# A change to a kernel

A Trainium2 kernel in Tile for eight cores. Each change is traced through the code before it is run; then its result is given, and at the end why.

## The inputs

From the reference program:

~~~python
D_MODEL = 2048
BATCH = 1
SEQ = 256
DEPTH = 2
GRID_W = 64
CTX_LEN = 256
HEAD_DIM = 128
A_Q_HEADS = 8
A_KV_HEADS = 2
B_Q_HEADS = 8
B_KV_HEADS = 2
WINDOW = 128
ATTN_BLOCK = 128
ROPE_THETA = 10000.0
AXIS_DIM = HEAD_DIM // 2
Q_WIDTH = (A_Q_HEADS + B_Q_HEADS) * HEAD_DIM
KV_WIDTH = (A_KV_HEADS + B_KV_HEADS) * HEAD_DIM
ATTN_IN_WIDTH = Q_WIDTH + 2 * KV_WIDTH
HYENA_ORDER = 2
HYENA_IN_WIDTH = (HYENA_ORDER + 1) * D_MODEL
SHORT_CONV = 3
FILTER_EMB = 33
FILTER_HIDDEN = 64
DECAY_TARGET = 1e-2
FAST_DECAY_PCT = 0.3
SLOW_DECAY_PCT = 1.5
MAX_DECAY = math.log(DECAY_TARGET) / FAST_DECAY_PCT
MIN_DECAY = math.log(DECAY_TARGET) / SLOW_DECAY_PCT
D_FF = 4 * D_MODEL
N_MOD = 6
N_ATTN_LAYERS = (DEPTH + 1) // 2
N_HYENA_LAYERS = DEPTH // 2
EPS = 1e-6
kernel_name = 'hybrid_swa_axial_hyena_dit_block'
~~~

The reference program's inputs, by name, type and shape, before any split over the cores:

~~~text
x: bfloat16 [1, 256, 2048]
c: bfloat16 [1, 2048]
ctx: bfloat16 [1, 256, 2048]
c_ctx: bfloat16 [2048]
mod_w: bfloat16 [2, 2048, 12288]
mod_b: bfloat16 [2, 12288]
norm_mix_g: bfloat16 [2, 2048]
norm_mlp_g: bfloat16 [2, 2048]
attn_w_in: bfloat16 [1, 2048, 3072]
attn_w_out: bfloat16 [1, 2048, 2048]
attn_sink: bfloat16 [1, 8]
attn_q_norm: bfloat16 [1, 128]
attn_k_norm: bfloat16 [1, 128]
hy_w_in: bfloat16 [1, 2048, 6144]
hy_b_in: bfloat16 [1, 6144]
hy_conv_w: bfloat16 [1, 3, 6144]
hy_conv_b: bfloat16 [1, 6144]
hy_f_w1: bfloat16 [1, 33, 64]
hy_f_b1: bfloat16 [1, 64]
hy_f_freq1: bfloat16 [1, 64]
hy_f_w2: bfloat16 [1, 64, 64]
hy_f_b2: bfloat16 [1, 64]
hy_f_freq2: bfloat16 [1, 64]
hy_f_w3: bfloat16 [1, 64, 4096]
hy_skip: bfloat16 [1, 2, 2048]
hy_w_out: bfloat16 [1, 2048, 2048]
hy_b_out: bfloat16 [1, 2048]
mlp_w1: bfloat16 [2, 2048, 8192]
mlp_w2: bfloat16 [2, 8192, 2048]
final_g: bfloat16 [2048]
~~~

## The kernel

This version passes the check below. Parts that the changes do not touch are left out, as marked.

~~~python
import contextlib
import math
import ml_dtypes
import numpy as np
import concourse.bass as bass
from concourse import mybir
BF = mybir.dt.bfloat16
F32 = mybir.dt.float32
HF = mybir.dt.float16
ALU = mybir.AluOpType
ACTF = mybir.ActivationFunctionType
AX = mybir.AxisListType
# ... lines 13 to 31 left out
def _hf(a):
    return np.ascontiguousarray(np.asarray(a, np.float32)).astype(np.float16)
def _tables():
    t = {}
    i = np.arange(128)
    per = np.zeros((8, 128, 258), np.float32)
    m0 = np.where(i[None, :] <= i[:, None], 0.0, NEG)
    m1 = np.where(i[:, None] <= i[None, :], 0.0, NEG)
    for r in range(8):
        f = 1.0 if r >= 4 else 0.0
        if r < 4:
            per[r, :, 0:128] = m0
            per[r, :, 128:256] = m1
        per[r, :, 256] = f
        per[r, :, 257] = 1.0 - f
    t["per"] = _bf(per)
    tok = np.arange(256, dtype=np.float32)
    row, col = np.floor(tok / 64), tok % 64
    inv = (10000.0 ** (-np.arange(0, 64, 2, dtype=np.float32) / 64)).astype(np.float32)
    ar, ac = row[:, None] * inv[None], col[:, None] * inv[None]
# ... lines 52 to 58 stand in the diff
    fw = np.concatenate([np.cos(ph), np.sin(ph)], 1)
    t["fw"] = _hf(fw.reshape(2, 128, 384).transpose(1, 0, 2))
    ph = om[:, None] * (n[None] + 128)
    iv = np.concatenate([np.cos(ph), np.sin(ph)], 0) / 192
    t["iv"] = _hf(iv.reshape(4, 96, 256).transpose(1, 0, 2))
    lt = np.linspace(0.0, 1.0, 256).astype(np.float32)[:, None]
    w = (2.0 * np.pi * np.arange(256, dtype=np.float32)[:, None] / 256).astype(np.float32)
    fr = np.linspace(1e-4, 15, 16).astype(np.float32)[None]
    feats = np.concatenate([lt, np.cos(fr * w), -np.sin(fr * w)], 1)
# ... lines 68 to 75 left out
def kernel(tc, ins, outs):
    nc = tc.nc
    V, S, G, PE = nc.vector, nc.scalar, nc.gpsimd, nc.tensor
    tb = {k: nc.inline_tensor(v, name="tb_" + k) for k, v in _tables().items()}
    pid = nc.partition_id()
    kvid = pid // 2
    with contextlib.ExitStack() as es:
        cp = es.enter_context(tc.sbuf_pool(name="const", bufs=1))
# ... lines 84 to 105 stand in the diff
            t = wtile([128, a, b])
            wload(t[:], src3)
            return t
        def psum(tag, shape):
            return ps.tile(list(shape), F32, name=tag, tag=tag, bufs={"acc": 4, "mm": 2, "sm": 2}[tag])
        _n = [0]
        def tmp(shape, dt, tag, bufs=2):
            _n[0] += 1
            return wk.tile(list(shape), dt, name=f"{tag}_{_n[0]}", tag=tag, bufs=bufs)
        def mod_w_chunks(l, j):
            src = ins["mod_w"][l, :, bass.ds(pid * 256 + j * 2048, 256)].rearrange("(p k) c -> p k c", k=16)
            return [wchunk(src[:, h * 8 : h * 8 + 8, :], 8, 256) for h in range(2)]
        def half_chunks(ap):
            v = ap.rearrange("(r h p) c -> h p r c", h=2, p=128)
            return [wchunk(v[h], 8, 256) for h in range(2)]
        def w1_chunks(l):
            v = ins["mlp_w1"][l].rearrange("(r h p) c -> h p r c", h=2, p=128)
            return [[wchunk(v[h, :, 2 * i : 2 * i + 2, :], 2, 1024) for i in range(4)] for h in range(2)]
        def w2_chunks(l):
# ... lines 125 to 131 stand in the diff
        prow = cp.tile([64, 256], BF, name="prow")
        V.memset(prow[:], 0.0)
        def six(ap, n):
            return ap.rearrange("(j c) -> j c", j=n)
        S.dma_start(out=prow[0:6, :], in_=six(ins["mod_b"][0, :], 6)[:, bass.ds(pid * 256, 256)])
# ... lines 137 to 150 stand in the diff
            t = wtile([128, 8, 2, 128])
            for q in range(2):
                src = wi[:, bass.ds(kvid * 128 + 2048 + q * 512, 128)]
# ... lines 154 to 180 stand in the diff
        V.memset(onesb[:], 1.0)
        mhalf = cp.tile([128, 4], F32, name="mhalf")
        V.memset(mhalf[:], -0.5)
        def rsqrt(out, ss, scale):
            n = out.shape[-1]
            a = tmp([128, 4], F32, "rsq_a")
            V.tensor_scalar(a[:, 0:n], ss, scale, EPS, op0=ALU.mult, op1=ALU.add)
            G.tensor_tensor(out, a[:, 0:n], mhalf[:, 0:n], op=ALU.pow)
# ... lines 189 to 194 left out
        prmT = cp.tile([128, 2, 64], F32, name="prmT")
# ... lines 196 to 201 left out
        def do_mod(l, j, n=1):
# ... lines 203 to 214 left out
            bias = prmT[:, :, l * 6 + j : l * 6 + j + 1]
            if n == 2:
                bias = bias.to_broadcast([128, 2, 2])
            V.tensor_tensor(m[:, :, 0:n], pm[:, :, 0:n], bias, op=ALU.add)
            mods[l, j] = m
        def exchange(dst, src, pattern, kind, stream):
            with tc.collective(replica_groups=RG, shared_outs=[dst[:]], sems=1, stream=stream) as cc:
# ... lines 222 to 231 stand in the diff
        e0 = cp.tile([128, 2, 2, 2], F32, name="e0")
        t1 = tmp([128, 2, 2], F32, "t1")
        V.tensor_scalar(t1[:], mods[0, 1][:], 1.0, None, op0=ALU.add)
        V.tensor_tensor(e0[:, 0], t1[:], prmT[:, :, 12:13].to_broadcast([128, 2, 2]), op=ALU.mult)
        V.tensor_copy(e0[:, 1], mods[0, 0][:])
        e0r = cp.tile([128, 8, 8], F32, name="e0r")
# ... lines 238 to 254 stand in the diff
        G.tensor_scalar(nf[:], ff[:, 0:1], -NEG, 0.0, op0=ALU.mult, op1=ALU.add)
        G.tensor_scalar(nf1[:], ff[:, 1:2], -1.0, 0.0, op0=ALU.mult, op1=ALU.add)
        G.tensor_scalar(nsink[:], snk[:], nf1[:, 0:1], nf[:, 0:1], op0=ALU.mult, op1=ALU.add)
# ... lines 258 to 283 stand in the diff
                hT[s, h] = wtile([128, 8, 256], HF)
            for h in range(2):
                for r in range(8):
                    c = (r * 2 + h) * 128
                    pt = psum("mm" if r % 2 else "sm", (128, 256))
                    for t in range(2):
                        PE.matmul(
# ... lines 291 to 308 left out
        def sqsum(out, in_):
            j = tmp([128, 128], BF, "sqj")
            S.activation(j[:], in_, ACTF.Square, accum_out=out)
        def rblend(out, ss):
            rsqrt(out, ss, 1.0 / 128)
            V.tensor_scalar(out, out, ff[:, 0:1], ff[:, 1:2], op0=ALU.mult, op1=ALU.add)
        make_h(1)
        for t in range(2):
            pt = psum("acc", (128, 256))
            kv_mm(pt[:], 1, t)
            kss = tmp([128, 1], F32, "kss")
            sqsum(kss[:], pt[:, 0:128])
            S.activation(vv[:, 2 + t, :], pt[:, 128:256], ACTF.Copy)
# ... lines 322 to 328 stand in the diff
        make_h(0)
        nrq, rqs = {}, {}
        for t in range(2):
            pt = psum("acc", (128, 4, 2, 2, 32))
            pf = pt[:].rearrange("p h a b c -> p h (a b c)")
            kv_mm(pf[:, 2:4, :].rearrange("p h d -> p (h d)"), 0, t)
            for h in range(2):
                for r in range(8):
                    PE.matmul(
                        pf[:, 0:2, :].rearrange("p h d -> p (h d)"),
                        hT[0, h][:, r, t * 128 : t * 128 + 128],
                        wq[h][:, r, :],
# ... lines 341 to 425 stand in the diff
            for t in range(2):
                PE.matmul(
                    pt[:, t * 128 : t * 128 + 128], xown[:, t, h * 128 : h * 128 + 128], ident[:], start=True, stop=True
# ... lines 429 to 438 stand in the diff
            a = cp.tile([128, 2, 1], F32, name=f"A{l}{j}")
            V.tensor_scalar(a[:], mods[l, j][:, :, 0:1], 1.0, None, op0=ALU.add)
            V.tensor_tensor(a[:], a[:], prmT[:, :, gcol : gcol + 1], op=ALU.mult)
            return a
        def send_shift(l, j):
            snd = cp.tile([128, 2], BF, name=f"shs{l}{j}")
            V.tensor_copy(snd[:], mods[l, j][:, :, 0])
            rv = cp.tile([128, 8, 2], BF, name=f"shr{l}{j}")
            gather(rv, snd[:], f"sh{l}{j}")
            return rv
        class XSend:
            def __init__(self, i, A):
                self.i, self.A = i, A
                self.rv = [None, None]
                self.sq = tmp([128, 2, 256], BF, "xsq")
            def half(self, h, pt, g):
                V.scalar_tensor_tensor(xT[:, h, :], pt, g[:, h, 0:1], xT[:, h, :], op0=ALU.mult, op1=ALU.add)
                snd = tmp([128, 256], BF, "xsnd")
# ... lines 457 to 463 stand in the diff
                    for h in range(2):
                        PE.matmul(
                            pss[:, t : t + 1],
                            self.sq[:, h, t * 128 : t * 128 + 128],
                            onesb[:],
# ... lines 469 to 480 left out
                for t in range(2):
                    rb = tmp([128, 128], F32, "rbb")
# ... lines 483 to 486 left out
        def out_proj(w, rv, g, xs):
            pts = [psum("mm", (128, 256)) for _ in range(2)]
# ... lines 489 to 514 left out
        def bc2(rsb):
            return rsb[:].unsqueeze(1).to_broadcast([128, 2, 256])
        def proj(accs, w_of, n_tiles, rv, hs):
            for n in range(n_tiles):
                for r in range(8):
                    PE.matmul(
                        accs[n // 2][:, n % 2, :],
                        w_of(hs, r, n),
                        rv[hs][:, r, :],
                        start=(n % 2 == 0 and hs == 0 and r == 0),
                        stop=(hs == 1 and r == 7),
                    )
        def mlp_up(w1, xs, shr, l):
# ... lines 528 to 542 stand in the diff
                    S.activation(u[:, n % 2], t[:, n % 2], ACTF.Relu, bias=b1[:, n : n + 1])
                eng = V if q == 3 else G
                eng.tensor_tensor(hid[:, 2 * q : 2 * q + 2, :], u[:], u[:], op=ALU.mult)
            return hid
        def mlp_down(w2, hid, i, after_first):
            res = []
            def reduce(rv):
                pt = psum("sm", (128, 256))
# ... lines 551 to 553 left out
            for h in range(2):
                snd = tmp([128, 8, 256], BF, "ysnd")
                for q in range(4):
                    pt = psum("mm", (128, 2, 256))
# ... lines 558 to 561 left out
                    if q % 2:
                        V.tensor_copy(snd[:, 2 * q : 2 * q + 2, :], pt[:])
                    else:
                        S.activation(snd[:, 2 * q : 2 * q + 2, :], pt[:], ACTF.Copy)
                    if h == 1 and q == 2:
                        after_first(lambda: reduce(res[0]))
                rv = recv(i, h)
                exchange(rv, snd[:], "R p S f -> S p R f", "rearrange", f"e{i}{h}")
# ... lines 570 to 580 stand in the diff
        hv = ins["hy_w_in"][0]
        hw = {}
        for j in (2, 0, 1):
            hw[j] = half_chunks(hv[:, bass.ds(pid * 256 + j * 2048, 256)])
        hid = mlp_up(w1, xs, sh03, 0)
# ... lines 586 to 589 left out
        xs = XSend(4, Acol(1, 13, 1))
        red1 = mlp_down(w2, hid, 3, lambda red: xs.half(0, red()[:], mods[0, 5]))
        JS = (2, 0, 1)
        def hw_of(hs, r, n):
            return hw[JS[n // 2]][hs][:, r, (n % 2) * 128 : (n % 2) * 128 + 128]
        accs = [psum("acc", (128, 2, 256)) for _ in range(3)]
        proj(accs, hw_of, 6, xs.rv, 0)
        xs.half(1, red1()[:], mods[0, 5])
# ... lines 598 to 694 stand in the diff
        w1 = w1_chunks(1)
# ... lines 696 to 726 stand in the diff
            for n in (2 * q, 2 * q + 1):
                for r in range(8):
                    PE.matmul(accs[q][:, n % 2, :], hw_of(1, r, n), xs.rv[1][:, r, :], start=False, stop=(r == 7 and n % 2 == 1))
        class Conv:
            def __init__(self, z, o, h, gate):
                self.z, self.o, self.h, self.gate = z, o, h, gate
            def fwd(self):
                z, o, h = self.z, self.o, self.h
                p1 = psum("sm", (128, 2, 128))
# ... lines 736 to 738 left out
                V.tensor_copy(zt[:], p1[:])
                p2 = psum("mm", (96, 4, 128))
                for g in range(4):
                    for t in range(2):
                        PE.matmul(p2[:, g, :], fw[:, t, g * 96 : g * 96 + 96], zt[:, t, :], start=(t == 0), stop=(t == 1))
                X = tmp([96, 4, 128], BF, "X")
                S.activation(X[:], p2[:], ACTF.Copy)
# ... lines 746 to 767 stand in the diff
        c1 = [Conv(us[2, h], 0, h, lambda h: us[0, h]) for h in range(2)]
        proj2(1)
# ... lines 770 to 779 left out
        for h in range(2):
            z2 = c2[h].inv()
            rv = recv(5, h)
# ... lines 783 to 791 left out
        xs = XSend(6, Acol(1, 15, 4))
# ... lines 793 to 836 left out
~~~

## The check

Each version is built for the chip and then run in the instruction-level simulator with its race detector on. The run must end, and the outputs must be finite and agree with the reference within bounds. A version can fail by a data race, a semaphore race, a deadlock, NaN or inf, wrong values, a read of memory that it has not written, or a refusal by the build. The simulator fills memory that was never written with NaN and refuses most reads of bytes that still belong to an earlier tile. Tile gives a tile its slot at its first write; tiles of one tag take their slots in the order in which the code first writes them, while other ready work may be reordered; a deadlock over slots is found when the kernel is built. The race detector takes semaphore waits and drains, with what follows from them, as order. Queue order serves between TensorE's matmuls and transposes, except in the row-tile case below; on another engine it does not order a compute instruction's write after an earlier compute instruction's read, whatever the distance. It also counts as data races, when nothing orders them, two engines on one PSUM bank and 32-partition quadrant, reads included; two matmuls from different row tiles of one tiling mode into one bank and quadrant; and two Pool instructions in which different Q7 cores both read or both write the same 16 partitions, the cores being counted from each operand's start partition. A wait on an engine's compute instruction covers its earlier compute instructions. Most reads of SBUF or PSUM bytes last written under another tensor's name are refused, padding included.

## Change 1, to the kernel above

~~~diff
--- before.py
+++ after.py
@@ -52,7 +52,7 @@
     cos = np.concatenate([np.cos(ar), np.cos(ar), np.cos(ac), np.cos(ac)], 1)
     sin = np.concatenate([-np.sin(ar), np.sin(ar), -np.sin(ac), np.sin(ac)], 1)
     cs = np.stack([cos, sin], 1).reshape(2, 128, 2, 128).transpose(1, 0, 2, 3)
-    t["rope"] = np.ascontiguousarray(cs.astype(np.float32))
+    t["rope"] = _hf(cs)
     n = np.arange(256, dtype=np.float64)
     om = 2 * np.pi * (np.arange(192) + 0.5) / 384
     ph = n[:, None] * om[None]
@@ -84,22 +84,21 @@
         wp = es.enter_context(tc.sbuf_pool(name="wts", bufs=1))
         wk = es.enter_context(tc.sbuf_pool(name="work", bufs=1))
         ps = es.enter_context(tc.psum_pool(name="ps", bufs=1))
-        NW = 21
+        NW = 24
         DEPTH = 3
         wn = [0]
         wdma = []
+        gates = []
+        SYNC = mybir.DependencyInfo(mybir.DependencyClass.Sync, mybir.DependencyReason.DATA)
         def wtile(shape, dt=BF):
             wn[0] += 1
             return wp.tile(list(shape), dt, name=f"w{wn[0]}", tag="w", bufs=NW)
         def wload(dst, src):
             d = nc.sync.dma_start(out=dst, in_=src)
             if len(wdma) >= DEPTH:
-                tc.add_manual_dep(
-                    d.ins,
-                    wdma[-DEPTH].ins.name,
-                    mybir.DependencyInfo(mybir.DependencyClass.Sync, mybir.DependencyReason.DATA),
-                    reason="weight stream depth",
-                )
+                tc.add_manual_dep(d.ins, wdma[-DEPTH].ins.name, SYNC, reason="weight stream depth")
+            while gates:
+                tc.add_manual_dep(d.ins, gates.pop().ins.name, SYNC, reason="exchange before weights")
             wdma.append(d)
             return d
         def wchunk(src3, a, b):
@@ -125,7 +124,6 @@
             v = ins["mlp_w2"][l].rearrange("(k p) c -> k p c", p=128)
             return [wchunk(v[i].unsqueeze(1), 1, 2048) for i in range(8)]
         ident = cp.tile([128, 128], BF, name="ident")
-        S.dma_start(out=ident[:], in_=tb["identb"][:, :])
         crow = cp.tile([128, 2, 16], BF, name="crow")
         S.dma_start(out=crow[:, 0, :], in_=ins["c"][0, :].rearrange("(p k) -> p k", k=16))
         S.dma_start(out=crow[:, 1, :], in_=ins["c_ctx"][:].rearrange("(p k) -> p k", k=16))
@@ -137,14 +135,24 @@
         S.dma_start(out=prow[6:12, :], in_=six(ins["mod_b"][1, :], 6)[:, bass.ds(pid * 256, 256)])
         S.dma_start(out=prow[12:14, :], in_=ins["norm_mix_g"][:, :])
         S.dma_start(out=prow[14:16, :], in_=ins["norm_mlp_g"][:, :])
-        wm = {}
-        wm[0, 1] = mod_w_chunks(0, 1)
-        wm[0, 0] = mod_w_chunks(0, 0)
-        xin = {}
-        for s, nm in ((1, "ctx"), (0, "x")):
+        S.dma_start(out=ident[:], in_=tb["identb"][:, :])
+        wm, xin = {}, {}
+        def x_load(s, nm):
             for t in range(2):
                 xin[s, t] = wtile([128, 2048])
                 wload(xin[s, t][:], ins[nm][0, t * 128 : t * 128 + 128, :])
+        ld = nc.sync.dma_start
+        x_load(1, "ctx")
+        wm[0, 1] = mod_w_chunks(0, 1)
+        wm[0, 0] = mod_w_chunks(0, 0)
+        per = cp.tile([128, 258], BF, name="per")
+        ld(out=per[:], in_=tb["per"][bass.ds(pid, 1), :, :].rearrange("o p c -> (o p) c"))
+        rope = cp.tile([128, 2, 2, 128], HF, name="rope")
+        ld(out=rope[:], in_=tb["rope"][:, :, :, :])
+        gqk = cp.tile([128, 2, 128], BF, name="gqk")
+        ld(out=gqk[:, 0, :], in_=ins["attn_q_norm"][0:1, :].to_broadcast([128, 128]))
+        ld(out=gqk[:, 1, :], in_=ins["attn_k_norm"][0:1, :].to_broadcast([128, 128]))
+        x_load(0, "x")
         wkv, wq = [], []
         wi = ins["attn_w_in"][0]
         for h in range(2):
@@ -154,27 +162,46 @@
                 wload(t[:, :, q, :], src.rearrange("(r h p) c -> h p r c", h=2, p=128)[h])
             wkv.append(t)
         wq = half_chunks(wi[:, bass.ds(pid * 256, 256)])
-        S.dma_start(out=prow[16:19, :], in_=six(ins["hy_b_in"][0, :], 3)[:, bass.ds(pid * 256, 256)])
+        snk = cp.tile([128, 2], BF, name="snk")
+        ld(out=snk[:], in_=ins["attn_sink"][0:1, :].to_broadcast([128, 2]))
+        for j in (2, 4, 3):
+            wm[0, j] = mod_w_chunks(0, j)
+        ld(out=prow[16:19, :], in_=six(ins["hy_b_in"][0, :], 3)[:, bass.ds(pid * 256, 256)])
         for k in range(3):
-            S.dma_start(
+            ld(
                 out=prow[19 + 3 * k : 22 + 3 * k, :], in_=six(ins["hy_conv_w"][0, k, :], 3)[:, bass.ds(pid * 256, 256)]
             )
-        S.dma_start(out=prow[28:31, :], in_=six(ins["hy_conv_b"][0, :], 3)[:, bass.ds(pid * 256, 256)])
-        S.dma_start(out=prow[31:33, :], in_=ins["hy_skip"][0])
-        S.dma_start(out=prow[33:34, :], in_=ins["hy_b_out"][:, :])
-        S.dma_start(out=prow[34:35, :], in_=ins["final_g"][:].unsqueeze(0))
-        per = cp.tile([128, 258], BF, name="per")
-        S.dma_start(out=per[:], in_=tb["per"][bass.ds(pid, 1), :, :].rearrange("o p c -> (o p) c"))
-        rope = cp.tile([128, 2, 2, 128], F32, name="rope")
-        S.dma_start(out=rope[:], in_=tb["rope"][:, :, :, :])
-        gqk = cp.tile([128, 2, 128], BF, name="gqk")
-        S.dma_start(out=gqk[:, 0, :], in_=ins["attn_q_norm"][0:1, :].to_broadcast([128, 128]))
-        S.dma_start(out=gqk[:, 1, :], in_=ins["attn_k_norm"][0:1, :].to_broadcast([128, 128]))
-        snk = cp.tile([128, 2], BF, name="snk")
-        S.dma_start(out=snk[:], in_=ins["attn_sink"][0:1, :].to_broadcast([128, 2]))
+        ld(out=prow[28:31, :], in_=six(ins["hy_conv_b"][0, :], 3)[:, bass.ds(pid * 256, 256)])
+        ld(out=prow[31:33, :], in_=ins["hy_skip"][0])
+        ld(out=prow[33:34, :], in_=ins["hy_b_out"][:, :])
+        ld(out=prow[34:35, :], in_=ins["final_g"][:].unsqueeze(0))
         xown = wk.tile([128, 2, 256], BF, name="xown", tag="xsq", bufs=2)
         for t in range(2):
-            S.dma_start(out=xown[:, t, :], in_=ins["x"][0, t * 128 : t * 128 + 128, bass.ds(pid * 256, 256)])
+            ld(out=xown[:, t, :], in_=ins["x"][0, t * 128 : t * 128 + 128, bass.ds(pid * 256, 256)])
+        wo = half_chunks(ins["attn_w_out"][0])
+        identf = cp.tile([128, 128], F32, name="identf")
+        ld(out=identf[:], in_=tb["identf"][:, :])
+        noffs = cp.tile([128, 2], F32, name="noffs")
+        ld(out=noffs[:], in_=tb["noffs"][:, :])
+        delta = tmp([128, 256], F32, "f_delta", 1)
+        ld(out=delta[:], in_=tb["delta"][bass.ds(pid, 1), :].to_broadcast([128, 256]))
+        feats = tmp([33, 256], F32, "f_feats", 1)
+        ld(out=feats[:], in_=tb["feats"][:, :])
+        fprow = cp.tile([4, 64], BF, name="fprow")
+        for k, nm in enumerate(("hy_f_b1", "hy_f_freq1", "hy_f_b2", "hy_f_freq2")):
+            ld(out=fprow[k : k + 1, :], in_=ins[nm][0:1, :])
+        fw1 = cp.tile([33, 64], BF, name="fw1")
+        ld(out=fw1[:], in_=ins["hy_f_w1"][0])
+        fw2 = cp.tile([64, 64], BF, name="fw2")
+        ld(out=fw2[:], in_=ins["hy_f_w2"][0])
+        fw3 = tmp([64, 2, 256], BF, "f_w3", 1)
+        ld(
+            out=fw3[:],
+            in_=ins["hy_f_w3"][0].rearrange("k (o c) -> k o c", o=2)[:, :, bass.ds(pid * 256, 256)],
+        )
+        w1 = w1_chunks(0)
+        fw = cp.tile([128, 2, 384], HF, name="fw")
+        ld(out=fw[:], in_=tb["fw"][:, :, :])
         onesf = cp.tile([128, 128], F32, name="onesf")
         V.memset(onesf[:], 1.0)
         onesb = cp.tile([128, 1], BF, name="onesb")
@@ -222,10 +249,11 @@
                 (rv,) = cc.sems
                 inc = cc.remote_dma_broadcast_einops(dst[:], src, remote_sem=rv, **{kind: pattern})
                 cc.wait_inc(rv, inc, acquire=[dst[:]])
+                return cc.last_trigger
         def gather(dst, src, stream):
-            exchange(dst, src, "R p f -> S p R f", "repeat", stream)
+            return exchange(dst, src, "R p f -> S p R f", "repeat", stream)
         def recv(i, h):
-            return wk.tile([128, 8, 256], BF, name=f"recv{i}{h}", tag=f"recv{i % 3}{h}", bufs=1)
+            return wk.tile([128, 8, 256], BF, name=f"recv{i}{h}", tag=f"recv{i % 2}{h}", bufs=1)
         param_cols(0, 16)
         do_mod(0, 1, 2)
         do_mod(0, 0, 2)
@@ -238,17 +266,27 @@
         gather(e0r, e0[:].rearrange("p a h s -> p (a h s)"), "e0")
         ff = cp.tile([128, 2], F32, name="ff")
         G.tensor_copy(ff[:], per[:, 256:258])
-        geff = cp.tile([128, 2, 2, 2, 32], F32, name="geff")
+        geff = cp.tile([128, 3, 2, 2, 32], HF, name="geff")
         gf = geff[:].rearrange("p q a b c -> p q (a b c)")
-        G.tensor_scalar(gf, gqk[:], ff[:, 0:1], ff[:, 1:2], op0=ALU.mult, op1=ALU.add)
-        G.tensor_scalar(gf[:, 0, :], gf[:, 0, :], 128.0**-0.5, 0.0, op0=ALU.mult, op1=ALU.add)
-        rt = cp.tile([128, 2, 2, 2, 2, 2, 32], F32, name="rt")
+        G.tensor_scalar(gf[:, 1:3], gqk[:], ff[:, 0:1], ff[:, 1:2], op0=ALU.mult, op1=ALU.add)
+        G.tensor_scalar(gf[:, 1, :], gf[:, 1, :], 128.0**-0.5, 0.0, op0=ALU.mult, op1=ALU.add)
+        G.tensor_copy(gf[:, 0, :], gf[:, 1, :])
+        rt = cp.tile([128, 2, 2, 3, 2, 2, 32], HF, name="rt")
         ropev = rope[:].rearrange("p t s (a b c) -> p t s a b c", a=2, b=2)
         for t in range(2):
-            for q in range(2):
-                G.tensor_tensor(rt[:, t, q, 0], geff[:, q], ropev[:, t, 0], op=ALU.mult)
-                for b in range(2):
-                    G.tensor_tensor(rt[:, t, q, 1, :, b], geff[:, q, :, 1 - b], ropev[:, t, 1, :, b], op=ALU.mult)
+            G.tensor_tensor(
+                rt[:, t, 0].rearrange("p q a b c -> p q (a b c)"),
+                gf,
+                rope[:, t, 0, :].unsqueeze(1).to_broadcast([128, 3, 128]),
+                op=ALU.mult,
+            )
+            for b in range(2):
+                G.tensor_tensor(
+                    rt[:, t, 1, :, :, b],
+                    geff[:, :, :, 1 - b],
+                    ropev[:, t, 1, :, b].unsqueeze(1).to_broadcast([128, 3, 2, 32]),
+                    op=ALU.mult,
+                )
         nsink = cp.tile([128, 2], F32, name="nsink")
         nf = cp.tile([128, 1], F32, name="nf")
         nf1 = cp.tile([128, 1], F32, name="nf1")
@@ -258,26 +296,25 @@
         kT = wk.tile([128, 512], HF, name="kT")
         qT = wk.tile([128, 2, 256], HF, name="qT")
         vv = wk.tile([128, 4, 128], BF, name="vv")
-        xss = cp.tile([128, 2, 2], F32, name="xss")
+        xss = cp.tile([128, 2, 2, 2], F32, name="xss")
         xrs = cp.tile([128, 2, 2], F32, name="xrs")
         hT = {}
         def make_h(s):
             xn = {}
             for t in range(2):
                 xn[t] = wtile([128, 2048], HF)
-                if t == 0:
-                    S.activation(xn[t][:], xin[s, t][:], ACTF.Square, accum_out=xss[:, s, t : t + 1])
-                else:
-                    V.scalar_tensor_tensor(
-                        xn[t][:],
-                        xin[s, t][:],
-                        1.0,
-                        xin[s, t][:],
-                        op0=ALU.mult,
-                        op1=ALU.mult,
-                        accum_out=xss[:, s, t : t + 1],
-                    )
-            rsqrt(xrs[:, s, :], xss[:, s, :], 1.0 / 2048)
+                S.activation(xn[t][:, 0:1024], xin[s, t][:, 0:1024], ACTF.Square, accum_out=xss[:, s, 0, t : t + 1])
+                V.scalar_tensor_tensor(
+                    xn[t][:, 1024:2048],
+                    xin[s, t][:, 1024:2048],
+                    1.0,
+                    xin[s, t][:, 1024:2048],
+                    op0=ALU.mult,
+                    op1=ALU.mult,
+                    accum_out=xss[:, s, 1, t : t + 1],
+                )
+            V.tensor_tensor(xss[:, s, 0, :], xss[:, s, 0, :], xss[:, s, 1, :], op=ALU.add)
+            rsqrt(xrs[:, s, :], xss[:, s, 0, :], 1.0 / 2048)
             for t in range(2):
                 V.tensor_scalar(xn[t][:], xin[s, t][:], xrs[:, s, t : t + 1], None, op0=ALU.mult)
             for h in range(2):
@@ -322,7 +359,7 @@
             rk = tmp([128, 1], F32, "rk")
             rblend(rk[:], kss[:])
             kn = tmp([128, 128], HF, "kn")
-            V.scalar_tensor_tensor(kn[:], pt[:, 0:128], rk[:, 0:1], gf[:, 1, :], op0=ALU.mult, op1=ALU.mult)
+            V.scalar_tensor_tensor(kn[:], pt[:, 0:128], rk[:, 0:1], gf[:, 2, :], op0=ALU.mult, op1=ALU.mult)
             p2 = psum("sm", (128, 128))
             PE.matmul(p2[:], kn[:], ident[:], start=True, stop=True)
             V.tensor_copy(kT[:, 256 + t * 128 : 384 + t * 128], p2[:])
@@ -341,85 +378,84 @@
                         start=(h == 0 and r == 0),
                         stop=(h == 1 and r == 7),
                     )
-            kss = tmp([128, 1], F32, "kss")
-            sqsum(kss[:], pf[:, 2, :])
-            qss = tmp([128, 2], F32, "qss")
-            for h in range(2):
-                sqsum(qss[:, h : h + 1], pf[:, h, :])
+            qk = tmp([128, 3, 2, 2, 32], HF, "qk")
+            qkf = qk[:].rearrange("p h a b c -> p h (a b c)")
+            S.activation(qkf, pf[:, 0:3, :], ACTF.Copy)
+            ssq = tmp([128, 3], F32, "ssq")
+            for h in (2, 0, 1):
+                sqsum(ssq[:, h : h + 1], pf[:, h, :])
             S.activation(vv[:, t, :], pf[:, 3, :], ACTF.Copy)
-            rk = tmp([128, 1], F32, "rk")
-            rblend(rk[:], kss[:])
-            dk = tmp([128, 128], HF, "dk")
-            V.tensor_scalar(dk[:], ident[:], rk[:, 0:1], None, op0=ALU.mult)
-            rqs[t] = tmp([128, 2], F32, "rq")
-            rblend(rqs[t][:], qss[:])
-            nrq[t] = tmp([128, 2], F32, "nrq")
-            V.tensor_scalar(nrq[t][:], rqs[t][:], -1.0, None, op0=ALU.mult)
-            ra = tmp([128, 3, 128], F32, "ra")
-            rb = tmp([128, 3, 2, 2, 32], F32, "rb")
-            rtf = rt[:].rearrange("p t q s a b c -> p t q s (a b c)")
-            V.tensor_tensor(ra[:, 2], pf[:, 2, :], rtf[:, t, 1, 0], op=ALU.mult)
+            rqs[t] = tmp([128, 3], F32, "rq")
+            rblend(rqs[t][:], ssq[:])
+            ra = tmp([128, 3, 128], HF, "ra")
+            rb = tmp([128, 3, 2, 2, 32], HF, "rb")
+            V.tensor_tensor(ra[:], qkf, rt[:, t, 0].rearrange("p q a b c -> p q (a b c)"), op=ALU.mult)
             for b in range(2):
-                V.tensor_tensor(rb[:, 2, :, b, :], pt[:, 2, :, 1 - b, :], rt[:, t, 1, 1, :, b, :], op=ALU.mult)
-            V.tensor_tensor(ra[:, 0:2], pf[:, 0:2, :], rtf[:, t, 0, 0].unsqueeze(1).to_broadcast([128, 2, 128]), op=ALU.mult)
-            for b in range(2):
-                V.tensor_tensor(
-                    rb[:, 0:2, :, b, :],
-                    pt[:, 0:2, :, 1 - b, :],
-                    rt[:, t, 0, 1, :, b, :].unsqueeze(1).to_broadcast([128, 2, 2, 32]),
-                    op=ALU.mult,
-                )
+                V.tensor_tensor(rb[:, :, :, b], qk[:, :, :, 1 - b], rt[:, t, 1, :, :, b], op=ALU.mult)
             qr = tmp([128, 3, 128], HF, "qr")
             V.tensor_tensor(qr[:], ra[:], rb[:].rearrange("p h a b c -> p h (a b c)"), op=ALU.add)
+            dk = tmp([128, 128], HF, "dk")
+            V.tensor_scalar(dk[:], ident[:], rqs[t][:, 2:3], None, op0=ALU.mult)
+            nrq[t] = tmp([128, 2], F32, "nrq")
+            V.tensor_scalar(nrq[t][:], rqs[t][:, 0:2], -1.0, None, op0=ALU.mult)
             p2 = psum("sm", (128, 3, 128))
             for h in range(3):
                 PE.matmul(p2[:, h, :], qr[:, h, :], dk[:] if h == 2 else ident[:], start=True, stop=True)
             V.tensor_copy(qT[:, :, t * 128 : t * 128 + 128], p2[:, 0:2, :])
             S.activation(kT[:, t * 128 : t * 128 + 128], p2[:, 2, :], ACTF.Copy)
-        orecv = []
-        for h in range(2):
-            st = tmp([128, 2, 8], F32, "st")
-            pT = tmp([128, 4, 256], BF, "pT")
-            pts, prs = {}, {}
-            for t in range(2):
-                pt = pts[t] = psum("mm", (128, 512))
-                PE.matmul(pt[:], qT[:, h, t * 128 : t * 128 + 128], kT[:], start=True, stop=False)
-                o = (1 - t) * 128
-                PE.matmul(pt[:, o : o + 128], ident[:], per[:, t * 128 : t * 128 + 128], start=False, stop=True)
-            for t in range(2):
-                V.tensor_reduce(st[:, t, 0:1], pts[t][:], axis=AX.X, op=ALU.max)
-                V.tensor_scalar(
-                    st[:, t, 1:2], st[:, t, 0:1], nrq[t][:, h : h + 1], nsink[:, h : h + 1], op0=ALU.mult, op1=ALU.min
-                )
-            for t in range(2):
-                prs[t] = tmp([128, 512], BF, "pr")
-                S.activation(
-                    prs[t][:], pts[t][:], ACTF.Exp, bias=st[:, t, 1:2], scale=rqs[t][:, h : h + 1], accum_out=st[:, t, 2:3]
-                )
-            V.tensor_tensor(
-                st[:, :, 3:4], st[:, :, 1:2], nsink[:, h : h + 1].unsqueeze(1).to_broadcast([128, 2, 1]), op=ALU.subtract
+        orecv, pts, prs, sts, pTs = [], {}, {}, {}, {}
+        def score(h, t):
+            pt = pts[h, t] = psum("acc", (128, 512))
+            PE.matmul(pt[:], qT[:, h, t * 128 : t * 128 + 128], kT[:], start=True, stop=False)
+            o = (1 - t) * 128
+            PE.matmul(pt[:, o : o + 128], ident[:], per[:, t * 128 : t * 128 + 128], start=False, stop=True)
+        def soft(h, t):
+            st = sts[h, t] = tmp([128, 8], F32, "st", 4)
+            V.tensor_reduce(st[:, 0:1], pts[h, t][:], axis=AX.X, op=ALU.max)
+            V.tensor_scalar(
+                st[:, 1:2], st[:, 0:1], nrq[t][:, h : h + 1], nsink[:, h : h + 1], op0=ALU.mult, op1=ALU.min
             )
-            S.activation(st[:, :, 4:5], st[:, :, 3:4], ACTF.Exp)
-            for t in range(2):
-                V.tensor_tensor(st[:, t, 5:6], st[:, t, 2:3], st[:, t, 4:5], op=ALU.add)
-                V.reciprocal(st[:, t, 6:7], st[:, t, 5:6])
-                dg = tmp([128, 128], BF, "dg")
-                V.tensor_scalar(dg[:], ident[:], st[:, t, 6:7], None, op0=ALU.mult)
-                p2 = psum("sm", (128, 4, 128))
-                for kt in range(4):
-                    PE.matmul(p2[:, kt, :], prs[t][:, kt * 128 : kt * 128 + 128], dg[:], start=True, stop=True)
-                if t:
-                    V.tensor_copy(pT[:, :, t * 128 : t * 128 + 128], p2[:])
-                else:
-                    S.activation(pT[:, :, t * 128 : t * 128 + 128], p2[:], ACTF.Copy)
-            po = psum("acc", (128, 256))
+            pr = prs[h, t] = tmp([128, 512], BF, "pr", 4)
+            S.activation(
+                pr[:], pts[h, t][:], ACTF.Exp, bias=st[:, 1:2], scale=rqs[t][:, h : h + 1], accum_out=st[:, 2:3]
+            )
+            S.activation(st[:, 4:5], nsink[:, h : h + 1], ACTF.Exp, scale=-1.0, bias=st[:, 1:2])
+        def turn(h, t):
+            st, pr = sts[h, t], prs[h, t]
+            if t == 0:
+                pTs[h] = tmp([128, 4, 256], BF, "pT")
+            V.tensor_tensor(st[:, 5:6], st[:, 2:3], st[:, 4:5], op=ALU.add)
+            V.reciprocal(st[:, 6:7], st[:, 5:6])
+            dg = tmp([128, 128], BF, "dg")
+            V.tensor_scalar(dg[:], ident[:], st[:, 6:7], None, op0=ALU.mult)
+            p2 = psum("sm", (128, 4, 128))
             for kt in range(4):
-                PE.matmul(po[:], vv[:, kt, :], pT[:, kt, :], start=(kt == 0), stop=(kt == 3))
+                PE.matmul(p2[:, kt, :], pr[:, kt * 128 : kt * 128 + 128], dg[:], start=True, stop=True)
+            if t:
+                V.tensor_copy(pTs[h][:, :, t * 128 : t * 128 + 128], p2[:])
+            else:
+                S.activation(pTs[h][:, :, t * 128 : t * 128 + 128], p2[:], ACTF.Copy)
+        def weigh(h):
+            po = psum("mm", (128, 256))
+            for kt in range(4):
+                PE.matmul(po[:], vv[:, kt, :], pTs[h][:, kt, :], start=(kt == 0), stop=(kt == 3))
             osend = tmp([128, 256], BF, "osend")
             V.tensor_copy(osend[:], po[:])
             rv = recv(1, h)
-            gather(rv, osend[:], f"e1{h}")
+            trig = gather(rv, osend[:], f"e1{h}")
             orecv.append(rv)
+            return trig
+        for h in range(2):
+            for t in range(2):
+                score(h, t)
+        for h in range(2):
+            for t in range(2):
+                soft(h, t)
+        for h in range(2):
+            for t in range(2):
+                turn(h, t)
+            trig = weigh(h)
+        gates.append(trig)
         xT = cp.tile([128, 2, 256], F32, name="xT")
         for h in range(2):
             pt = psum("sm", (128, 256))
@@ -429,10 +465,6 @@
                 )
             V.tensor_copy(xT[:, h, :], pt[:])
         param_cols(16, 35)
-        wo = half_chunks(ins["attn_w_out"][0])
-        for j in (2, 4, 3):
-            wm[0, j] = mod_w_chunks(0, j)
-        w1 = w1_chunks(0)
         for j in (2, 4, 3):
             do_mod(0, j)
         def Acol(l, gcol, j):
@@ -457,7 +489,7 @@
                 V.tensor_scalar(snd[:], xT[:, h, :], self.A[:, h, 0:1], None, op0=ALU.mult)
                 S.activation(self.sq[:, h, :], xT[:, h, :], ACTF.Square)
                 self.rv[h] = recv(self.i, h)
-                gather(self.rv[h], snd[:], f"e{self.i}{h}")
+                self.trig = gather(self.rv[h], snd[:], f"e{self.i}{h}")
             def norms(self):
                 pss = psum("sm", (128, 2))
                 for t in range(2):
@@ -528,15 +560,15 @@
             def w_of(hs, r, n):
                 return w1[hs][r // 2][:, r % 2, n * 128 : n * 128 + 128]
             accs = [psum("acc", (128, 2, 256)) for _ in range(4)]
-            proj(accs, w_of, 8, xs.rv, 0)
             b1 = cp.tile([128, 8], F32, name=f"b1{l}")
             col_bias(w_of, 8, shr, b1)
+            proj(accs, w_of, 8, xs.rv, 0)
             hid = tmp([128, 8, 256], BF, "hid", 1)
             for q in range(4):
                 for n in (2 * q, 2 * q + 1):
                     for r in range(8):
                         PE.matmul(accs[q][:, n % 2, :], w_of(1, r, n), xs.rv[1][:, r, :], start=False, stop=(r == 7 and n % 2 == 1))
-                t = tmp([128, 2, 256], F32, "mt")
+                t = tmp([128, 2, 256], F32, "hu")
                 V.tensor_tensor(t[:], accs[q][:], bc2(xs.rsb), op=ALU.mult)
                 u = tmp([128, 2, 256], BF, "mu")
                 for n in (2 * q, 2 * q + 1):
@@ -570,11 +602,89 @@
                 res.append(rv)
             return lambda: reduce(res[1])
         sh03 = send_shift(0, 3)
-        identf = cp.tile([128, 128], F32, name="identf")
-        S.dma_start(out=identf[:], in_=tb["identf"][:, :])
         xs = XSend(2, Acol(0, 14, 4))
+        fpT = cp.tile([64, 4], F32, name="fpT")
+        pf = psum("sm", (64, 4))
+        PE.matmul(pf[:], fprow[:], ident[0:4, 0:4], start=True, stop=True)
+        V.tensor_copy(fpT[:], pf[:])
+        fw1f = cp.tile([33, 64], F32, name="fw1f")
+        G.tensor_copy(fw1f[:], fw1[:])
+        fw2f = cp.tile([64, 64], F32, name="fw2f")
+        G.tensor_copy(fw2f[:], fw2[:])
+        MAGIC = 12582912.0
+        def sin_layer(out, pt, c):
+            u = tmp([64, 256], F32, "f_su", 1)
+            V.tensor_scalar(u[:], pt, fpT[:, c : c + 1], fpT[:, c + 1 : c + 2], op0=ALU.add, op1=ALU.mult)
+            n = tmp([64, 256], F32, "f_sn", 1)
+            V.tensor_scalar(n[:], u[:], 1.0 / (2 * math.pi), MAGIC, op0=ALU.mult, op1=ALU.add)
+            V.tensor_scalar(n[:], n[:], -MAGIC, None, op0=ALU.add)
+            V.scalar_tensor_tensor(u[:], n[:], -2 * math.pi, u[:], op0=ALU.mult, op1=ALU.add)
+            V.tensor_scalar(u[:], u[:], math.pi, -math.pi, op0=ALU.min, op1=ALU.max)
+            S.activation(out, u[:], ACTF.Sin)
+        decay = tmp([128, 2, 256], F32, "pT")
+        for t in range(2):
+            S.activation(decay[:, t, :], delta[:], ACTF.Exp, scale=noffs[:, t : t + 1])
+        p1 = psum("sm", (64, 256))
+        PE.matmul(p1[:], fw1f[:], feats[:], start=True, stop=True)
+        hid1 = tmp([64, 256], F32, "f_hid1", 1)
+        sin_layer(hid1[:], p1[:], 0)
+        p1 = psum("sm", (64, 256))
+        PE.matmul(p1[:], fw2f[:], hid1[:], start=True, stop=True)
+        hid2 = tmp([64, 256], BF, "f_hid2", 1)
+        sin_layer(hid2[:], p1[:], 2)
         out_proj(wo, orecv, mods[0, 2], xs)
+        gates.append(xs.trig)
+        hf = tmp([128, 2, 2, 256], BF, "P")
+        hsq = tmp([128, 2, 2, 256], BF, "P")
+        for t in range(2):
+            p1 = psum("sm", (128, 2, 256))
+            PE.matmul(
+                p1[:].rearrange("p o c -> p (o c)"),
+                hid2[:, t * 128 : t * 128 + 128],
+                fw3[:].rearrange("p o c -> p (o c)"),
+                start=True,
+                stop=True,
+            )
+            V.tensor_tensor(hf[:, t], p1[:], decay[:, t, :].unsqueeze(1).to_broadcast([128, 2, 256]), op=ALU.mult)
+            G.tensor_tensor(hsq[:, t], hf[:, t], hf[:, t], op=ALU.mult)
+        pn = psum("sm", (128, 4))
+        for o in range(2):
+            for h in range(2):
+                for t in range(2):
+                    PE.matmul(
+                        pn[:, o * 2 + h : o * 2 + h + 1],
+                        hsq[:, t, o, h * 128 : h * 128 + 128],
+                        onesb[:],
+                        start=(t == 0),
+                        stop=(t == 1),
+                    )
+        hn = cp.tile([128, 4], F32, name="hn")
+        rsqrt(hn[:], pn[:], 1.0)
+        hrn = cp.tile([128, 4], F32, name="hrn")
+        V.reciprocal(hrn[:], hn[:])
+        dsk = cp.tile([128, 4, 128], BF, name="dsk")
+        for o in range(2):
+            for h in range(2):
+                k = o * 2 + h
+                V.tensor_tensor(hrn[:, k : k + 1], hrn[:, k : k + 1], prmT[:, h, 31 + o : 32 + o], op=ALU.mult)
+                V.tensor_scalar(dsk[:, k, :], ident[:], hrn[:, k : k + 1], None, op0=ALU.mult)
+        Hf = cp.tile([96, 2, 4, 256], BF, name="Hf")
+        Hn = cp.tile([96, 2, 2, 256], BF, name="Hn")
+        for o in range(2):
+            for g2 in range(2):
+                p1 = psum("sm", (96, 2, 256))
+                for g in range(2):
+                    gg = g2 * 2 + g
+                    for t in range(2):
+                        PE.matmul(
+                            p1[:, g, :], fw[:, t, gg * 96 : gg * 96 + 96], hf[:, t, o, :], start=(t == 0), stop=(t == 1)
+                        )
+                V.tensor_copy(Hf[:, o, 2 * g2 : 2 * g2 + 2, :], p1[:])
+                if g2:
+                    S.activation(Hn[:, o], p1[:], ACTF.Copy, scale=-1.0)
         w2 = w2_chunks(0)
+        iv = cp.tile([96, 4, 256], HF, name="iv")
+        ld(out=iv[:], in_=tb["iv"][:, :, :])
         wm[0, 5] = mod_w_chunks(0, 5)
         for j in (1, 0):
             wm[1, j] = mod_w_chunks(1, j)
@@ -598,97 +708,6 @@
         xs.norms()
         b6 = cp.tile([128, 6], F32, name="b6")
         col_bias(hw_of, 6, sh10, b6)
-        fw = cp.tile([128, 2, 384], HF, name="fw")
-        S.dma_start(out=fw[:], in_=tb["fw"][:, :, :])
-        iv = cp.tile([96, 4, 256], HF, name="iv")
-        S.dma_start(out=iv[:], in_=tb["iv"][:, :, :])
-        feats = tmp([33, 256], F32, "f_feats", 1)
-        S.dma_start(out=feats[:], in_=tb["feats"][:, :])
-        noffs = cp.tile([128, 2], F32, name="noffs")
-        S.dma_start(out=noffs[:], in_=tb["noffs"][:, :])
-        delta = tmp([128, 256], F32, "f_delta", 1)
-        S.dma_start(out=delta[:], in_=tb["delta"][bass.ds(pid, 1), :].to_broadcast([128, 256]))
-        fprow = cp.tile([4, 64], BF, name="fprow")
-        for k, nm in enumerate(("hy_f_b1", "hy_f_freq1", "hy_f_b2", "hy_f_freq2")):
-            S.dma_start(out=fprow[k : k + 1, :], in_=ins[nm][0:1, :])
-        fw1 = cp.tile([33, 64], BF, name="fw1")
-        S.dma_start(out=fw1[:], in_=ins["hy_f_w1"][0])
-        fw2 = cp.tile([64, 64], BF, name="fw2")
-        S.dma_start(out=fw2[:], in_=ins["hy_f_w2"][0])
-        fw3 = tmp([64, 2, 256], BF, "f_w3", 1)
-        S.dma_start(
-            out=fw3[:],
-            in_=ins["hy_f_w3"][0].rearrange("k (o c) -> k o c", o=2)[:, :, bass.ds(pid * 256, 256)],
-        )
-        fpT = cp.tile([64, 4], F32, name="fpT")
-        pf = psum("sm", (64, 4))
-        PE.matmul(pf[:], fprow[:], ident[0:4, 0:4], start=True, stop=True)
-        V.tensor_copy(fpT[:], pf[:])
-        fw1f = cp.tile([33, 64], F32, name="fw1f")
-        G.tensor_copy(fw1f[:], fw1[:])
-        fw2f = cp.tile([64, 64], F32, name="fw2f")
-        G.tensor_copy(fw2f[:], fw2[:])
-        MAGIC = 12582912.0
-        def sin_layer(out, pt, c):
-            u = tmp([64, 256], F32, "f_su", 1)
-            V.tensor_scalar(u[:], pt, fpT[:, c : c + 1], fpT[:, c + 1 : c + 2], op0=ALU.add, op1=ALU.mult)
-            n = tmp([64, 256], F32, "f_sn", 1)
-            V.tensor_scalar(n[:], u[:], 1.0 / (2 * math.pi), MAGIC, op0=ALU.mult, op1=ALU.add)
-            V.tensor_scalar(n[:], n[:], -MAGIC, None, op0=ALU.add)
-            V.scalar_tensor_tensor(u[:], n[:], -2 * math.pi, u[:], op0=ALU.mult, op1=ALU.add)
-            V.tensor_scalar(u[:], u[:], math.pi, -math.pi, op0=ALU.min, op1=ALU.max)
-            S.activation(out, u[:], ACTF.Sin)
-        decay = tmp([128, 2, 256], F32, "f_decay", 1)
-        for t in range(2):
-            S.activation(decay[:, t, :], delta[:], ACTF.Exp, scale=noffs[:, t : t + 1])
-        p1 = psum("sm", (64, 256))
-        PE.matmul(p1[:], fw1f[:], feats[:], start=True, stop=True)
-        hid1 = tmp([64, 256], F32, "f_hid1", 1)
-        sin_layer(hid1[:], p1[:], 0)
-        p1 = psum("sm", (64, 256))
-        PE.matmul(p1[:], fw2f[:], hid1[:], start=True, stop=True)
-        hid2 = tmp([64, 256], BF, "f_hid2", 1)
-        sin_layer(hid2[:], p1[:], 2)
-        hf = tmp([128, 2, 2, 256], BF, "f_hf", 1)
-        hsq = tmp([128, 2, 2, 256], BF, "f_hsq", 1)
-        for t in range(2):
-            p1 = psum("sm", (128, 2, 256))
-            PE.matmul(
-                p1[:].rearrange("p o c -> p (o c)"),
-                hid2[:, t * 128 : t * 128 + 128],
-                fw3[:].rearrange("p o c -> p (o c)"),
-                start=True,
-                stop=True,
-            )
-            V.tensor_tensor(hf[:, t], p1[:], decay[:, t, :].unsqueeze(1).to_broadcast([128, 2, 256]), op=ALU.mult)
-            G.tensor_tensor(hsq[:, t], hf[:, t], hf[:, t], op=ALU.mult)
-        pn = psum("sm", (128, 4))
-        for o in range(2):
-            for h in range(2):
-                for t in range(2):
-                    PE.matmul(
-                        pn[:, o * 2 + h : o * 2 + h + 1],
-                        hsq[:, t, o, h * 128 : h * 128 + 128],
-                        onesb[:],
-                        start=(t == 0),
-                        stop=(t == 1),
-                    )
-        hn = cp.tile([128, 4], F32, name="hn")
-        rsqrt(hn[:], pn[:], 1.0)
-        Hf = cp.tile([96, 2, 4, 256], BF, name="Hf")
-        Hn = cp.tile([96, 2, 2, 256], BF, name="Hn")
-        for o in range(2):
-            for g2 in range(2):
-                p1 = psum("sm", (96, 2, 256))
-                for g in range(2):
-                    gg = g2 * 2 + g
-                    for t in range(2):
-                        PE.matmul(
-                            p1[:, g, :], fw[:, t, gg * 96 : gg * 96 + 96], hf[:, t, o, :], start=(t == 0), stop=(t == 1)
-                        )
-                V.tensor_copy(Hf[:, o, 2 * g2 : 2 * g2 + 2, :], p1[:])
-                if g2:
-                    S.activation(Hn[:, o], p1[:], ACTF.Copy, scale=-1.0)
         hwo = half_chunks(ins["hy_w_out"][0])
         for j in (2, 4, 3):
             wm[1, j] = mod_w_chunks(1, j)
@@ -696,31 +715,31 @@
         w2 = w2_chunks(1)
         wm[1, 5] = mod_w_chunks(1, 5)
         us = {}
+        wsum = cp.tile([128, 2, 3], F32, name="wsum")
+        G.tensor_tensor(wsum[:], prmT[:, :, 19:22], prmT[:, :, 22:25], op=ALU.add)
+        G.tensor_tensor(wsum[:], wsum[:], prmT[:, :, 25:28], op=ALU.add)
         def u_finish(q):
             j = JS[q]
             b = tmp([128, 2], F32, "mb")
             V.tensor_tensor(b[:], b6[:, 2 * q : 2 * q + 2], prmT[:, :, 16 + j], op=ALU.add)
-            t = tmp([128, 2, 256], F32, "mt")
-            V.tensor_tensor(t[:], accs[q][:], bc2(xs.rsb), op=ALU.mult)
-            for h in range(2):
-                u = tmp([128, 258], F32, "hu")
-                G.memset(u[:, 0:1], 0.0)
-                G.memset(u[:, 257:258], 0.0)
-                S.activation(u[:, 1:257], t[:, h], ACTF.Identity, bias=b[:, h : h + 1])
+            t = tmp([128, 2, 258], F32, "hu")
+            G.tensor_scalar(t[:, :, 0], b[:], -1.0, 0.0, op0=ALU.mult, op1=ALU.add)
+            G.tensor_scalar(t[:, :, 257], b[:], -1.0, 0.0, op0=ALU.mult, op1=ALU.add)
+            b2 = tmp([128, 2], F32, "mb2")
+            G.tensor_tensor(b2[:], b[:], wsum[:, :, j], op=ALU.mult)
+            G.tensor_tensor(b2[:], b2[:], prmT[:, :, 28 + j], op=ALU.add)
+            V.tensor_tensor(t[:, :, 1:257], accs[q][:], bc2(xs.rsb), op=ALU.mult)
+            for h in range(2):
                 acc = tmp([128, 256], F32, "hacc")
                 S.activation(
-                    acc[:],
-                    u[:, 1:257],
-                    ACTF.Identity,
-                    scale=prmT[:, h, 22 + j : 23 + j],
-                    bias=prmT[:, h, 28 + j : 29 + j],
+                    acc[:], t[:, h, 1:257], ACTF.Identity, scale=prmT[:, h, 22 + j : 23 + j], bias=b2[:, h : h + 1]
                 )
                 V.scalar_tensor_tensor(
-                    acc[:], u[:, 0:256], prmT[:, h, 19 + j : 20 + j], acc[:], op0=ALU.mult, op1=ALU.add
+                    acc[:], t[:, h, 0:256], prmT[:, h, 19 + j : 20 + j], acc[:], op0=ALU.mult, op1=ALU.add
                 )
                 o = wk.tile([128, 256], BF, name=f"u{j}{h}")
                 V.scalar_tensor_tensor(
-                    o[:], u[:, 2:258], prmT[:, h, 25 + j : 26 + j], acc[:], op0=ALU.mult, op1=ALU.add
+                    o[:], t[:, h, 2:258], prmT[:, h, 25 + j : 26 + j], acc[:], op0=ALU.mult, op1=ALU.add
                 )
                 us[j, h] = o
         def proj2(q):
@@ -746,22 +765,23 @@
                 hs = slice(h * 128, h * 128 + 128)
                 P = self.P = tmp([96, 4, 2, 128], BF, "P")
                 V.tensor_tensor(P[:, 0], X[:, 0:2], Hf[:, o, 0:2, hs], op=ALU.mult)
+                G.tensor_tensor(P[:, 2], X[:, 2:4], Hn[:, o, :, hs], op=ALU.mult)
                 V.tensor_tensor(P[:, 1], X[:, 0:2], Hf[:, o, 2:4, hs], op=ALU.mult)
-                V.tensor_tensor(P[:, 2], X[:, 2:4], Hn[:, o, :, hs], op=ALU.mult)
                 V.tensor_tensor(P[:, 3], X[:, 2:4], Hf[:, o, 0:2, hs], op=ALU.mult)
             def inv(self):
                 z, o, h = self.z, self.o, self.h
                 p1 = psum("sm", (128, 256))
+                k = o * 2 + h
+                PE.matmul(p1[:], dsk[:, k, :], z[:], start=True, stop=False)
                 n = 0
-                for a, base in ((0, 0), (1, 2), (2, 0), (3, 2)):
+                for a, base in ((0, 0), (1, 2), (3, 2), (2, 0)):
                     for g in range(2):
-                        PE.matmul(p1[:], self.P[:, a, g, :], iv[:, base + g, :], start=(n == 0), stop=(n == 7))
+                        PE.matmul(p1[:], self.P[:, a, g, :], iv[:, base + g, :], start=False, stop=(n == 7))
                         n += 1
-                y = tmp([128, 256], F32, "cy")
-                S.activation(y[:], p1[:], ACTF.Copy, scale=hn[:, o * 2 + h : o * 2 + h + 1])
-                V.scalar_tensor_tensor(y[:], z[:], prmT[:, h, 31 + o : 32 + o], y[:], op0=ALU.mult, op1=ALU.add)
                 zz = tmp([128, 256], BF, f"cz{o}{h}", 1)
-                V.tensor_tensor(zz[:], y[:], self.gate(h)[:], op=ALU.mult)
+                V.scalar_tensor_tensor(
+                    zz[:], p1[:], hn[:, k : k + 1], self.gate(h)[:], op0=ALU.mult, op1=ALU.mult
+                )
                 return zz
         proj2(0)
         u_finish(0)
~~~

### Trace

1. The hunks, in order.
   - Rope table and `rope` tile: F32 becomes HF.
   - `NW` goes from 21 to 24 slots of tag "w". `gates` adds Sync edges on weight loads.
   - The `ident` load moves later. The ctx tiles load first.
   - `per`, `rope`, `gqk`, `snk`, the rest of `prow` and `xown` move from the S queue to the sync queue.
   - `wm[0, 2/4/3]`, `wo` and `w1_chunks(0)` move ahead of attention. The filter inputs and `fw` are hoisted too.
   - `exchange` returns `cc.last_trigger`. The recv tag becomes `i % 2`.
   - `geff` and `rt` get three rows in HF.
   - `make_h` splits the squares by halves into `xss[:, s, 0/1, t]`.
   - Attention is split into score/soft/turn/weigh. Scores go to "acc", `po` to "mm".
   - The old loads of `wo`, `wm` and `w1` are deleted. `col_bias` moves before `proj`.
   - The filter block moves around `out_proj`, with `decay` on tag "pT" and `hf`, `hsq` on tag "P". `dsk` is new.
   - `u_finish` folds the bias into the edges. `Conv.inv` adds the skip by a matmul.

2. rt and geff. `gf[:, 1:3]` is written from `gqk`, row 1 is scaled, and row 0 is copied from row 1. All three rows are written before `rt` reads them. `rt[:, t, 0]` is whole, and `rt[:, t, 1, :, :, b]` covers b = 0 and 1. `kn` now reads `gf[:, 2, :]`, the k row. The operands are SBUF on Pool and start at partition 0, so each core keeps its own partitions. Closed.

3. Attention values. The sink term was exp(st1 - nsink). The new line is `S.activation(st[:, 4:5], nsink[:, h : h + 1], ACTF.Exp, scale=-1.0, bias=st[:, 1:2])`, and the Trainium skill's ScalarE page gives func(scale * in + bias), which is the same number. `pr` and `st` have 4 buffers for 4 live pairs. "acc" holds four score tiles of 2 KiB, one bank each. Values hold.

4. u_finish. Column 0 of `t` is -b, so with b folded in the edge tap contributes 0. The bias is b·(w0+w1+w2) + conv_b, and `wsum` sums columns 19, 22 and 25 plus j. Column 257 is written as well, so `u[:, 2:258]`'s successor reads only written bytes. Closed.

5. Conv.inv. The old result was hn·p1 + skip·z, times the gate. The new one is hn·(p1 + (skip/hn)·z)·gate, with `hrn` = skip/hn. The matmul with `dsk` starts the group and the eight others continue it to n = 7. Swapping a = 3 before a = 2 keeps the bases 2 and 0. Equal.

6. Shared tags. `decay` takes 2·256·4 = 2048 bytes per partition, as does `pT` with 4·256·2. `hf` takes 2·2·256·2 = 2048, as does `P` with 4·2·128·2. `recv` with i % 2 reuses buffers two exchanges later; the local reads of `orecv` come before exchange 3 in the code. Remote ordering rests on `tc.collective(... shared_outs=[dst[:]])`, whose behaviour is not printed.

7. Tag "w". `wtile` uses `tag="w", bufs=NW`, so 24 slots. The first writes in code order are:
   - `x_load(1, "ctx")`: tiles 1-2.
   - `wm[0, 1]`: 3-4, since `mod_w_chunks` makes one chunk per h in range(2).
   - `wm[0, 0]`: 5-6.
   - `x_load(0, "x")`: 7-8.
   - `wkv`: 9-10. `wq` by `half_chunks`: 11-12.
   - `for j in (2, 4, 3)`: 13-18.
   - `wo`: 19-20.
   - `w1_chunks(0)`, 2 by 4 chunks: 21-28.
   
   Then `make_h(1)` takes `xn[t] = wtile([128, 2048], HF)` for tiles 29-30 and `hT` for 31-32. The older order had 12 loads before `make_h`, plus 8 tiles from its two calls: 20, inside 21 slots.

8. Can 25-28 get slots? They need four releases. `do_mod(0, 1, 2)` and `do_mod(0, 0, 2)` stand before `make_h` and are the consumers of tiles 3-6. Of the loaded tiles they need only `crow`, `prow`, `ident` and those weights, so four slots come free and tiles 25-28 land. At that point the live tiles are ctx 2, x 2, wkv 2, wq 2, wm 6, wo 2 and w1 8: exactly 24.

9. Can tile 29 get a slot? Its first write is `S.activation(xn[t][:, 0:1024], xin[s, t][:, 0:1024], ...)` or the V half beside it. One of the 24 must be released.
   - ctx `xin`: read by that instruction and again by `V.tensor_scalar(xn[t][:], xin[s, t][:], ...)`. Both write `xn`, which needs the slot.
   - x `xin`: read by `make_h(0)`, which needs later tiles of the tag.
   - `wkv`, `wq`: read by matmuls on `hT`, made from `xn`.
   - `wo`: read with `orecv`, after attention.
   - `w1`: read in `mlp_up`, later still.
   - `wm[0, 2/4/3]`: read by `do_mod(0, j)`, which stands after attention.

10. Can `do_mod(0, 2)` run early, since its data does not depend on attention? It writes `pm` in PSUM (its lines are left out). The three psum tags take 4 + 2 + 2 = 8 banks, all of PSUM, so `pm` has to belong to "acc", "mm" or "sm". `make_h(1)` first writes `psum("mm" if r % 2 else "sm", ...)` with matmuls on `xn`, and the ctx loop first writes "acc" with matmuls on `hT`. Tiles of a tag are first written in code order, so whichever tag `pm` has, an earlier tile that waits on `xn` stands in front. The early release does not come.

11. Could `xn` be written before `w1`? The same order rule for tag "w" puts tiles 21-28 ahead of 29. The loads of `w1` do not wait on `gates`, which is still empty there; the depth edges point only backwards. So all 28 go first, then tile 29 waits for a slot whose release needs tile 29.

12. Forecast. The arithmetic, shared tags and new operands close in steps 2 to 6, apart from the unprinted exchange internals. Step 9 finds a cycle over the slots of "w" that holds on every schedule and is met while the kernel is built, before any value or race can show. A deadlock is expected.

Verdict before the run: it deadlocks (chance of passing: 6 in 100).

### Result

The version deadlocked.

~~~text
concourse.bass_interp.DeadlockException: Deadlock detected!
Tile recv30_1624 (needed by I-1626, InstRemoteDMABroadcastHostgenTriggerAnt from kernel.py::248) is waiting for a slot of tag 'recv10' of pool 'work' (bufs=1); all of that tag's slots are held by recv10_757.
Tile w29_345 (needed by I-346, InstActivation from kernel.py::306) is waiting for a slot of tag 'w' of pool 'wts' (bufs=24); all of that tag's slots are held by w10_150, w11_153, w12_155, w13_159, w14_161, w15_163, w16_165, w17_167, w18_169, w19_182, w1_124, w20_184, w21_205, w22_207, w23_209, w24_211, w25_213, w26_215, w27_217, w28_219, w2_126, w7_143, w8_145, w9_147.
If the tiles on a line above must be live at the same time, raise bufs= for their tag or give some of them another tag.
Core 0, ins I-349, InstActivation from kernel.py::306 deadlocked waiting for instruction I-346, InstActivation from kernel.py::306 to start in instruction I-349
Core 0, ins I-350, InstTensorScalarPtr from kernel.py::307 deadlocked waiting for instruction I-346, InstActivation from kernel.py::306 to start in instruction I-350
Core 0, ins I-351, InstTensorTensor from kernel.py::316 deadlocked waiting for instruction I-346, InstActivation from kernel.py::306 to complete in instruction I-351
Core 0, ins I-351, InstTensorTensor from kernel.py::316 deadlocked waiting for instruction I-350, InstTensorScalarPtr from kernel.py::307 to complete in instruction I-351
Core 0, ins I-351, InstTensorTensor from kernel.py::316 deadlocked waiting for instruction I-347, InstTensorScalarPtr from kernel.py::307 to complete in instruction I-351
Core 0, ins I-351, InstTensorTensor from kernel.py::316 deadlocked waiting for instruction I-349, InstActivation from kernel.py::306 to complete in instruction I-351
Core 0, ins I-353, InstTensorScalarPtr from kernel.py::214 deadlocked waiting for instruction I-346, InstActivation from kernel.py::306 to complete in instruction I-353
[cut]
~~~

## Trying a fix

Steps 7 to 11 found it. The message's w29_345, first written by I-346, is tile 29, and the 24 holders are the tiles step 8 counts as live. recv30_1624 waits downstream. The repair moves w1's first writes behind both make_h calls, still ahead of attention scores.

~~~diff
--- before.py
+++ after.py
@@ -200,5 +200,4 @@
             in_=ins["hy_f_w3"][0].rearrange("k (o c) -> k o c", o=2)[:, :, bass.ds(pid * 256, 256)],
         )
-        w1 = w1_chunks(0)
         fw = cp.tile([128, 2, 384], HF, name="fw")
         ld(out=fw[:], in_=tb["fw"][:, :, :])
@@ -365,4 +364,5 @@
             V.tensor_copy(kT[:, 256 + t * 128 : 384 + t * 128], p2[:])
         make_h(0)
+        w1 = w1_chunks(0)
         nrq, rqs = {}, {}
         for t in range(2):
~~~

Twenty loads minus the four consumed mod_w tiles leave 16, so make_h(1) makes 20. The four tiles of make_h(0) then fit in 24. The eight w1 tiles wait only for ctx, x, xn and hT tiles, whose readers need no w1. recv30 waits on recv10, which out_proj reads first. Risks are a later fault in the shared tags, the gates or the fp16 values that the deadlock hid, and the left-out lines. Chance of passing: 77 in 100.

The patched version passed the check.

The run confirms that moving `w1_chunks(0)` alone cures the slot cycle. `wm[0, 2/4/3]` and `wo` stay hoisted. It gives up starting the `w1` loads ahead of `make_h`, but they stay ahead of the scores. Calling recv30 downstream, and saying that `out_proj` reads `orecv` first, rests partly on left-out lines of `out_proj`. No run tested the change's other hunks singly, and the patched version was not run on a chip.

## Why change 1 failed

By the check's rule, tiles of one tag are first written in code order, so a load hoisted above `make_h` claims its slot first, even where its readers come after attention. Before the change 12 loads and the 8 tiles of the two `make_h` calls came to 20, inside 21 slots, and `wo`, `wm[0, 2/4/3]` and `w1` were loaded only after attention. After it 28 loads stand in front; four are released, the other 24 hold every slot, and none of them can be released before tile 29 is written.

On a chip. The build stops while the instructions are being ordered, so no program exists and nothing reaches a chip.

The trace in hindsight. The forecast of a deadlock was right, and steps 7 to 9 and 11 decided it. Step 10 rested on left-out lines of `do_mod`, which it marked; the holders in the message agree with its result.

Step 6 left the exchange internals open. The patched version keeps the `i % 2` recv tag, the "pT" and "P" sharing, `dsk` and the folded bias, so the check accepts them together; this is a simulator result. The trace did not foresee the recv30 line, which is likely secondary, since it is gone once the "w" cycle is.

To carry over. When weight loads are hoisted above a stage that takes tiles of the same tag, number the first writes in code order, subtract the tiles that can be released without a later tile of the tag, add those tiles of the stage that must be live at the same time, and compare with `bufs`.
